# A change to a kernel

A Trainium2 kernel in Tile. Each change is traced through the code before it is run; then its result is given, and at the end why.

## The inputs

From the reference program:

~~~python
D_MODEL = 1024
BATCH = 1
SEQ = 256
DEPTH = 1
N_HEADS = 8
HEAD_DIM = 64
N_KV = 2
GQA = N_HEADS // N_KV
CMP_BLOCK = 32
CMP_STRIDE = 16
SLC_BLOCK = 64
N_SLC = 16
WINDOW = 512
Q_BLOCK = 128
SLC_Q_BLOCK = 64
FORCE_SCORE = 1e4
SCALE = 1.0 / math.sqrt(HEAD_DIM)
CONV_WIDTH = D_MODEL
CONV_K = 3
D_FF = 4 * D_MODEL
EPS = 1e-6
NEG_INF = -1e30
QW = N_HEADS * HEAD_DIM
KVW = N_KV * HEAD_DIM
SPLITS = (QW, KVW, KVW, KVW, KVW, KVW, KVW, 3 * N_HEADS,
          CONV_WIDTH, CONV_WIDTH, CONV_WIDTH, D_MODEL, D_MODEL)
PROJ_WIDTH = sum(SPLITS)
SPLIT_POINTS = tuple(int(v) for v in np.cumsum(SPLITS)[:-1])
N_MEM = 256
CONV_CH = D_MODEL
CONV_WIDTH_2 = 31
HEAD_DIM_2 = D_MODEL // N_HEADS
ATTN_W = N_HEADS * HEAD_DIM_2
IDX_HEADS = 8
IDX_DIM = 64
TOPK_MAX = 256
X_HEADS = 4
X_HEAD_DIM = 128
X_W = X_HEADS * X_HEAD_DIM
D_FF_2 = 4 * D_MODEL
IN_SIZES = (CONV_CH, CONV_CH, ATTN_W, ATTN_W, ATTN_W, IDX_HEADS * IDX_DIM, IDX_DIM, IDX_HEADS, D_MODEL, D_MODEL)
def setup_inputs(seed=0):
    out = dict(first_inputs(seed))
    for name, value in second_inputs(seed + 1).items():
        if name != "x":
            out[name + "_2"] = value
    return out
def setup_inputs(seed=0):
    import zlib
    import numpy as np
    out = dict(_drawn_inputs(seed))
    spreads = {}
    factors = {'q_norm_g': 3.203,
     'k_norm_g': 3.974,
     'cmp_pos_k': 8.0,
     'norm_mix_g_2': 5.628,
     'b_gate_2': 8.0,
     'conv_b_2': 6.58,
     'conv_ln_g_2': 8.0,
     'conv_ln_b_2': 8.0,
     'norm_x_g_2': 8.0,
     'norm_mem_g_2': 8.0,
     'norm_ffn_g_2': 11.317,
     'norm_final_g_2': 8.061}
    for name, (base, spread) in spreads.items():
        noise = np.random.default_rng([zlib.crc32(name.encode()), seed]).standard_normal(out[name].shape)
        drawn = base * np.exp(spread * noise) if base else spread * noise
        out[name] = __import__('jax').numpy.asarray(drawn.astype(out[name].dtype))
    for name, factor in factors.items():
        out[name] = (out[name] * factor).astype(out[name].dtype)
    return out
~~~

## The kernel

This version passes the check below. Parts that the changes do not touch are left out, as marked.

~~~python
from contextlib import ExitStack
import numpy as np
import concourse.bass as bass
import concourse.tile as tile
from concourse import mybir
from concourse._compat import with_exitstack
F32 = mybir.dt.float32
F32R = mybir.dt.float32r
AF = mybir.ActivationFunctionType
ALU = mybir.AluOpType
AX = mybir.AxisListType.X
PE = mybir.EngineType.PE
T = 256
D = 1024
EPS = 1e-6
MASKED = -1e30
PICKED = -3e38
PAR = {}
def _par_layout():
    off = 0
    for name, n in (
        ("norm1", 8), ("norm2", 8), ("mix", 8), ("nx", 8), ("nmem", 8), ("nffn", 8),
        ("conv3", 24), ("conv31", 248), ("convb", 8), ("lng", 8), ("lnb", 8), ("bgate", 16),
        ("qg", 1), ("kg", 3), ("posk", 16), ("posv", 16),
    ):
        PAR[name] = (off, n)
        off += n
    PAR["_"] = (off, 0)
_par_layout()
N_PAR = PAR["_"][0]
CST = {}
def _cst_layout():
    off = 0
    for name, n in (("ident", 128), ("bones", 128), ("dup", 128), ("rep", 128), ("causal", 384), ("ndist", 384), ("biasc", 256), ("vmask", 8), ("rslope", 8)):
        CST[name] = (off, n)
        off += n
    CST["_"] = (off, 0)
_cst_layout()
N_CST = CST["_"][0]
class Split:
    def __init__(self, raw=None):
        self.parts = []
        self.raws = raw
    def raw(self, k):
        return self.raws[k // 4][:, k % 4]
    def add(self, hi, lo, n):
        for i in range(n):
            self.parts.append((hi, lo, i))
    def hi(self, k):
        h, _, i = self.parts[k]
        return h[:, i, :]
    def lo(self, k):
        _, l, i = self.parts[k]
        return l[:, i, :]
class Stream:
    def __init__(self, tc, ctx, wall, wtok, wkiwi, order, ahead):
        self.nc = tc.nc
        self.raw = ctx.enter_context(tc.tile_pool(name="wraw", bufs=RAW_BUFS))
        self.sp = ctx.enter_context(tc.tile_pool(name="wsp", bufs=SPLIT_BUFS))
        self.src = {"main": wall, "nat": wall, "tok": wtok, "kiwi": wkiwi}
        self.order = order
        self.ahead = ahead
        self.count = {"main": 0, "tok": 0, "kiwi": 0}
        self.loaded = 0
        self.ready = []
        self.raws = []
        self.used = 0
    def load(self, pieces=1, between=None):
        if self.loaded >= len(self.order):
            return
        kind = self.order[self.loaded]
# ... lines 72 to 77 left out
        raw = self.raw.tile([128, 2048], F32, name="wr", tag="wr")
# ... lines 79 to 84 left out
    def split(self, between=None):
        if not self.raws:
            return
        kind, raw, n, pieces = self.raws.pop(0)
        if kind == "nat":
            self.ready.append((raw, None))
            return
        hi = self.sp.tile([128, 2048], F32R, name="wh", tag="wh")
        lo = self.sp.tile([128, 2048], F32R, name="wl", tag="wl")
# ... lines 94 to 101 left out
    def next(self):
        while self.loaded < min(len(self.order), self.used + self.ahead + LOAD_AHEAD):
            self.load()
        while len(self.ready) + self.used < min(len(self.order), self.used + self.ahead):
            self.split()
        self.used += 1
        return self.ready.pop(0)
RAW_BUFS = 3
LOAD_AHEAD = 2
NATIVE = ()
SPLIT_BUFS = 3
AHEAD = 3
H_BUFS = 25
CONV_RATE = (1, 1)
CONV_ACT = (2, 3)
WARM = 40
STATS_LAG = 2
URGENT = 400
CONV_URGENT = 0
MANUAL = {PE}
@with_exitstack
def hybrid_conformer_kernel(ctx, tc, stop, dbg, xT, memT, wall, wtok, wkiwi, wcmp, par_d, cst_d, gfin_d, out):
    nc = tc.nc
    V, A, G, P = nc.vector, nc.scalar, nc.gpsimd, nc.tensor
    const = ctx.enter_context(tc.tile_pool(name="const", bufs=1))
    half = ctx.enter_context(tc.tile_pool(name="half", bufs=H_BUFS))
    sm = ctx.enter_context(tc.tile_pool(name="sm", bufs=2))
    psm = ctx.enter_context(tc.tile_pool(name="psm", bufs=4, space=bass.MemoryType.PSUM))
    pss = ctx.enter_context(tc.tile_pool(name="pss", bufs=3, space=bass.MemoryType.PSUM))
    pso = ctx.enter_context(tc.tile_pool(name="pso", bufs=1, space=bass.MemoryType.PSUM))
# ... lines 132 to 134 left out
    W = Stream(tc, ctx, wall, wtok, wkiwi, order, AHEAD)
    def B8(dt=F32, name="a"):
        return [H4(dt, name), H4(dt, name)]
    def at(t, k, n=1):
        h = t[k // 4]
        return h[:, k % 4] if n == 1 else h[:, k % 4:k % 4 + n]
    def H4(dt=F32, name="h"):
        return half.tile([128, 4, T], dt, name=name, tag="H")
    def S(shape, name, bufs=None, dt=F32):
        return sm.tile(shape, dt, name=name, tag=name, bufs=bufs) if bufs else sm.tile(shape, dt, name=name, tag=name)
    def PS(name="s"):
        return pss.tile([128, 512], F32, name=name, tag="s")
    def bc(ap, n):
        return ap.unsqueeze(1).to_broadcast([128, n, ap.shape[-1]])
    def dump(name, ap):
        if dbg is not None and name in dbg:
            nc.sync.dma_start(out=dbg[name], in_=ap)
    def add8(sp, hi, lo):
        for hf in range(2):
            sp.add(hi[hf], lo[hf], 4)
    side = []
    later = []
    def step(g):
        gen, urgent = g
        try:
            if urgent:
                with tc.high_priority(offset=urgent):
                    next(gen)
            else:
                next(gen)
        except StopIteration:
            side.remove(g)
    def pump(n=1):
        for _ in range(n):
            now = [f for k, f in later if k == 0]
            later[:] = [(k - 1, f) for k, f in later if k]
            for f in now:
                f()
            for g in list(side):
                step(g)
    def drain(g):
        while g in side:
            step(g)
    def start(gen, urgent=None):
        side.append((gen, URGENT if urgent is None else urgent))
        return side[-1]
    ALL8 = list(range(8))
    def mm3(ps_ap, wh, wl, xh, xl, first, last):
        P.matmul(out=ps_ap, lhsT=wh, rhs=xh, start=first, stop=False, skip_group_check=True)
        P.matmul(out=ps_ap, lhsT=wh, rhs=xl, start=False, stop=False, skip_group_check=True)
        P.matmul(out=ps_ap, lhsT=wl, rhs=xh, start=False, stop=last, skip_group_check=True)
    class Feat:
        def __init__(self, act, kts, evac, kmajor=False):
            self.act, self.kts, self.evac, self.kmajor = act, kts, evac, kmajor
            self.nch = len(kts) // 4
            self.ps = None
        def chunk(self, c, pumps=True):
            if self.ps is None:
                self.ps = [psm.tile([128, 2, T], F32, name="m", tag="m") for _ in range(2)]
# ... lines 194 to 200 left out
            def one(kk, o):
                k = ks[kk]
                sl = slice(o * 128, o * 128 + 128)
                first = c == 0 and kk == 0 and o % 2 == 0
                last = end and kk == 3
                if wl is None:
                    P.matmul(out=ps[o // 2][:, o % 2], lhsT=wh[:, kk, sl], rhs=act.raw(k), start=first, stop=last, skip_group_check=True)
                else:
                    mm3(ps[o // 2][:, o % 2], wh[:, kk, sl], wl[:, kk, sl], act.hi(k), act.lo(k), first, last)
            if not end or self.kmajor:
                for kk in range(4):
                    for o in range(4):
                        one(kk, o)
                    if kk == 1 and pumps:
                        pump()
                if end:
                    for b in range(2):
                        self.evac(ps[b], 2 * b, 2)
            else:
                for b in range(2):
# ... lines 221 to 223 left out
                    self.evac(ps[b], 2 * b, 2)
                    if b == 0 and pumps:
                        pump()
            if pumps:
                pump()
    class Tok:
        def __init__(self, act, kts, n, evac):
            self.act, self.kts, self.n, self.evac = act, kts, n, evac
            self.nch = len(kts) // 4
            self.ps = None
        def chunk(self, c, pumps=True):
            if self.ps is None:
                self.ps = [psm.tile([128, 512], F32, name="m", tag="m") for _ in range(2)]
# ... lines 237 to 243 left out
            def one(kk, tt):
                k = ks[kk]
                tk = slice(tt * 128, tt * 128 + 128)
                first, last = c == 0 and kk == 0, end and kk == 3
                o = ps[tt][:, :n]
                if wl is None:
                    P.matmul(out=o, lhsT=act.raw(k)[:, tk], rhs=wh[:, kk, :], start=first, stop=last)
                    return
                xh, xl = act.hi(k)[:, tk], act.lo(k)[:, tk]
                P.matmul(out=o, lhsT=xh, rhs=wh[:, kk, :], start=first, stop=False)
                P.matmul(out=o, lhsT=xh, rhs=wl[:, kk, :], start=False, stop=False)
                P.matmul(out=o, lhsT=xl, rhs=wh[:, kk, :], start=False, stop=last)
            if not end:
                for kk in range(4):
                    for tt in range(2):
                        one(kk, tt)
                    if kk == 1 and pumps:
                        pump()
            else:
                for tt in range(2):
                    for kk in range(4):
                        one(kk, tt)
                    self.evac(ps[tt][:, :n], tt)
                    if tt == 0 and pumps:
                        pump()
            if pumps is True:
                pump()
    def prod(gs, pair=False):
        if pair:
            for c in range(gs[0].nch):
                for g in gs:
                    g.chunk(c)
        else:
            for g in gs:
                for c in range(g.nch):
                    g.chunk(c)
    def group(act, kts, evac, kmajor=False):
        prod([Feat(act, kts, evac, kmajor)])
    def tok_group(act, kts, n, evac):
        prod([Tok(act, kts, n, evac)])
    def split_into(hi, lo, src, n, slot0, scale=None):
        h, l = at(hi, slot0, n), at(lo, slot0, n)
        if n == 1:
            src = src[:, 0]
        if scale is None:
            A.activation(out=h, in_=src, func=AF.Copy)
            V.tensor_sub(l, src, h.bitcast(F32))
        else:
            A.activation(out=h, in_=src, func=AF.Copy, scale=scale)
            V.scalar_tensor_tensor(out=l, in0=src, scalar=scale, in1=h.bitcast(F32), op0=ALU.mult, op1=ALU.subtract)
    def split_gain(hi, lo, src, ks, gname):
        o = PAR[gname][0]
        for k in ks:
            g = par[:, o + k:o + k + 1]
            A.activation(out=at(hi, k), in_=at(src, k), func=AF.Copy, scale=g)
            V.scalar_tensor_tensor(out=at(lo, k), in0=at(src, k), scalar=g, in1=at(hi, k).bitcast(F32),
                                   op0=ALU.mult, op1=ALU.subtract)
    def sq_sum(src, name):
        s = S([128, 2, T], "ssum", 1)
        for hf in range(2):
            sq = H4(name="sq")
            A.activation(out=sq, in_=src[hf], func=AF.Square)
            V.tensor_reduce(out=s[:, hf], in_=sq.rearrange("p k t -> p t k"), axis=AX, op=ALU.add)
        return s
    def col_stats(s):
        ps = PS()
        for tt in range(2):
            for hf in range(2):
                P.matmul(out=ps[:, tt:tt + 1], lhsT=s[:, hf, tt * 128:tt * 128 + 128], rhs=ones[:, 0:1],
                         start=(hf == 0), stop=(hf == 1))
        return ps[:, 0:2]
    def rstd_col(ps, n, name):
        ms = S([128, 2], "ms")
        r = const.tile([128, 2], F32, name=name)
        V.tensor_scalar(ms, ps, 1.0 / n, EPS, op0=ALU.mult, op1=ALU.add)
        G.tensor_tensor(r, ms, mhalf[:, 0:2], op=ALU.pow)
        return r
    def rstd_into(r, ps, n):
        ms = S([128, 2], "ms")
        V.tensor_scalar(ms, ps, 1.0 / n, EPS, op0=ALU.mult, op1=ALU.add)
        G.tensor_tensor(r, ms, mhalf[:, 0:2], op=ALU.pow)
    def dump2(name, t):
        if dbg is not None and name in dbg:
            for hf in range(2):
                nc.sync.dma_start(out=dbg[name][:, 4 * hf:4 * hf + 4], in_=t[hf])
    def col_diag(col):
        dg = S([128, 2, 128], "diag")
        for tt in range(2):
            V.tensor_scalar(dg[:, tt], ident, col[:, tt:tt + 1], None, op0=ALU.mult)
        return dg
    def diag_bcast(dg):
        ps = PS()
        for tt in range(2):
            P.matmul(out=ps[:, tt * 128:tt * 128 + 128], lhsT=ones, rhs=dg[:, tt])
        return ps[:, 0:T]
    par = const.tile([128, N_PAR], F32, name="par")
    cst = const.tile([128, N_CST], F32, name="cst")
    ones = const.tile([128, 128], F32, name="ones")
    mhalf = const.tile([128, 24], F32, name="mhalf")
    def C(name):
        o, n = CST[name]
        return cst[:, o:o + n]
# ... lines 346 to 348 left out
    with tc.manual_schedule(engines=MANUAL):
# ... lines 350 to 352 left out
        warm = psm.tile([128, 2, T], F32, name="m", tag="m")
# ... lines 354 to 356 left out
        par0 = const.tile([128, 8], F32, name="par0")
        nc.sync.dma_start(out=par0, in_=par_d[:, 0:8])
        def load_x(c):
            nc.sync.dma_start(out=at(x, c), in_=xT[:, c])
# ... lines 361 to 374 left out
        def split_x(k):
            g = par0[:, k:k + 1]
            A.activation(out=at(xh, k), in_=at(x, k), func=AF.Copy, scale=g)
            V.scalar_tensor_tensor(out=at(xl, k), in0=at(x, k), scalar=g, in1=at(xh, k).bitcast(F32),
                                   op0=ALU.mult, op1=ALU.subtract)
# ... lines 380 to 383 left out
        def norm1_side():
# ... lines 385 to 391 left out
            r2 = const.tile([128, 2], F32, name="r1sq")
            V.tensor_tensor(r2, r, r, op=ALU.mult)
            c1["r2_64"] = const.tile([128, 2], F32, name="r1sq64")
            V.tensor_scalar(c1["r2_64"], r2, 1.0 / 64, None, op0=ALU.mult)
            c1["rh"] = const.tile([128, 2], F32, name="r1h")
# ... lines 397 to 410 left out
        def ev_q(ps, o, n):
            A.activation(out=q[:, o:o + n], in_=ps, func=AF.Copy, scale=par[:, qgo:qgo + 1])
            A.activation(out=sqq[:, o:o + n], in_=ps, func=AF.Square)
# ... lines 414 to 417 left out
        R = h_b[:, 2:4].rearrange("p t (c d) -> p t c d", c=4)
# ... lines 419 to 421 left out
        def ev_k(ps, o, n):
            if o == 2:
                for i in range(2):
                    A.activation(out=kg[:, i], in_=ps[:, i], func=AF.Copy, scale=par[:, kgo + 1 + i:kgo + 2 + i])
                A.activation(out=sqk, in_=ps, func=AF.Square)
                return
            for i in range(2):
                V.tensor_tensor(kcv[:, i].rearrange("p l m -> p m l"), ps[:, i].rearrange("p (m l) -> p m l", l=2),
                                c1["rb"].rearrange("p (m l) -> p m l", l=2), op=ALU.mult)
            for l in range(2):
                for g in range(2):
                    nc.sync.dma_start(out=E[64 * l:64 * l + 64, :, g], in_=kcv[64 * g:64 * g + 64, :, l])
        group(xs, ALL8, ev_k)
        gate = const.tile([128, 2, 24], F32, name="gate")
        def ev_tok(ps, tt):
            A.activation(out=vtok[:, tt], in_=ps[:, 0:256], func=AF.Copy, scale=c1["r"][:, tt:tt + 1])
            A.activation(out=gate[:, tt], in_=ps[:, 256:280], func=AF.Tanh, scale=c1["rh"][:, tt:tt + 1])
            V.tensor_scalar(gate[:, tt], gate[:, tt], 1.0, 0.5, op0=ALU.add, op1=ALU.mult)
        tok_group(xs, ALL8, 280, ev_tok)
        oh, ol = H4(F32R, "oh"), H4(F32R, "ol")
        def attention1():
# ... lines 443 to 449 left out
            ms = const.tile([128, 24], F32, name="msqk")
            co = const.tile([128, 24], F32, name="coqk")
# ... lines 452 to 492 left out
            vc = const.tile([32, 64], F32, name="vc")
            A.activation(out=vc, in_=pv[0:32, 0:64], func=AF.Copy)
            sqc = const.tile([128, 16], F32, name="sqc")
            kcr = const.tile([128, 16], F32, name="kcr")
# ... lines 497 to 505 left out
            msc = const.tile([128, 16], F32, name="msc")
            V.tensor_scalar(msc, pm[:, 0:16], 1.0 / 64, EPS, op0=ALU.mult, op1=ALU.add)
            G.tensor_tensor(msc, msc, mhalf[:, 0:16], op=ALU.pow)
            kcb = const.tile([128, 2, 16], F32, name="kcb")
# ... lines 510 to 519 left out
            sc = const.tile([128, 2, 8, 16], F32, name="sc")
            m16 = const.tile([128, 16], F32, name="m16")
# ... lines 522 to 538 left out
            yield
            ps = PS()
            pct = const.tile([128, 2, 128], F32, name="pct")
            for tt in range(2):
                P.transpose(out=ps[:, tt * 128:tt * 128 + 128], in_=sc[:, tt].rearrange("p c i -> p (c i)"), identity=ident)
            A.activation(out=pct, in_=ps[:, 0:256].rearrange("p (t c) -> p t c", t=2), func=AF.Copy)
            yield
            cs_ = const.tile([128, 2, 8], F32, name="cs_")
            V.tensor_tensor(cs_, rq, bc(C("rslope"), 2), op=ALU.mult)
            chunks = [(tt, j, g) for tt in range(2) for j in range(4) for g in range(2)]
            live = {}
            for n in range(len(chunks) + 3):
                if n < len(chunks):
                    tt, j, g = chunks[n]
                    S_ = 128 * (tt + 1)
                    tk = slice(tt * 128, tt * 128 + 128)
                    rows = slice(64 * g, 64 * g + 64)
                    slope = 2.0 ** -(4 * g + j + 1)
                    ps = PS()
                    psv = ps.rearrange("p (b s) -> p b s", b=2)
                    for br in range(2):
                        P.matmul(out=psv[:, br, 0:S_], lhsT=q[rows, j, tk], rhs=kn[rows, br, 0:S_])
                    pr = S([128, 2, T], "pr", 4)
                    V.scalar_tensor_tensor(out=pr[:, :, 0:S_], in0=psv[:, :, 0:S_], scalar=cs_[:, tt, 2 * j + g:2 * j + g + 1],
                                           in1=bc(ndist[tt], 2), op0=ALU.mult, op1=ALU.add)
                    mx = S([128, 4], "mx", 5)
                    V.tensor_reduce(out=mx[:, 0:2], in_=pr[:, :, 0:S_], axis=AX, op=ALU.max)
                    V.tensor_scalar(mx[:, 0:2], mx[:, 0:2], -slope, None, op0=ALU.mult)
                    for br in range(2):
                        A.activation(out=pr[:, br, 0:S_], in_=pr[:, br, 0:S_], func=AF.Exp, bias=mx[:, br:br + 1], scale=slope,
                                     accum_out=mx[:, 2 + br:3 + br])
                    V.reciprocal(mx[:, 2:4], mx[:, 2:4])
                    V.tensor_tensor(mx[:, 2:4], mx[:, 2:4], gate[:, tt, 8 + 4 * g + j:17 + 4 * g + j:8], op=ALU.mult)
                    for br in range(2):
                        V.tensor_scalar(pr[:, br, 0:S_], pr[:, br, 0:S_], mx[:, 2 + br:3 + br], None, op0=ALU.mult)
                    live[n] = pr
                if 2 <= n < len(chunks) + 2:
                    tt, j, g = chunks[n - 2]
                    nb = tt + 1
                    pr = live.pop(n - 2)
                    ps = PS()
                    psv = ps.rearrange("p (r b t) -> p r b t", r=2, b=2)
                    for br in range(2):
                        for b in range(nb):
                            P.transpose(out=psv[:, br, b], in_=pr[:, br, b * 128:b * 128 + 128], identity=ident)
                    pt = S([128, 2, 2, 128], "pt", 3)
                    A.activation(out=pt[:, :, 0:nb], in_=psv[:, :, 0:nb], func=AF.Copy)
                    live["t", n - 2] = pt
                if n >= 3 and chunks[n - 3][2] == 1:
                    tt, j, _ = chunks[n - 3]
                    nb = tt + 1
                    pts = [live.pop(("t", n - 4)), live.pop(("t", n - 3))]
                    po = pso.tile([128, 512], F32, name="o", tag="o")
                    P.matmul(out=po[:, 0:128], lhsT=vall[:, 2 * j:2 * j + 2].rearrange("p g e -> p (g e)"),
                             rhs=pct[:, tt], start=True, stop=False, skip_group_check=True)
                    for br in range(2):
                        for b in range(nb):
                            for g in range(2):
                                c0 = br * 128 + 64 * g
                                P.matmul(out=po[64 * g:64 * g + 64, 0:128], lhsT=vtok[:, b, c0:c0 + 64], rhs=pts[g][:, br, b],
                                         start=False, stop=(br == 1 and b == nb - 1), skip_group_check=True)
                    tk = slice(tt * 128, tt * 128 + 128)
                    A.activation(out=oh[:, j, tk], in_=po[:, 0:128], func=AF.Copy)
# ... lines 602 to 610 left out
            def ev_c(ps, o, n):
                V.tensor_tensor(cs[:, o:o + n], ps, bc(c1["rb2"], n), op=ALU.mult)
            def ev_x(ps, o, n):
                V.tensor_tensor(cs[:, o:o + n], ps, cs[:, o:o + n], op=ALU.mult)
# ... lines 615 to 634 left out
                def ev_g(ps, o, n):
                    d = dst[hf][:, o:o + n]
                    V.tensor_tensor(d, ps, bc(c1["rb"], n), op=ALU.mult)
                    A.activation(out=d, in_=d, func=AF.Tanh, scale=0.5)
# ... lines 639 to 641 left out
            def ev_bb(ps, o, n):
                V.scalar_tensor_tensor(out=m1[hf][:, o:o + n], in0=tb[hf][:, o:o + n], scalar=1.0, in1=ps,
                                       op0=ALU.add, op1=ALU.mult)
# ... lines 645 to 651 left out
        def ba(hf):
            def ev_ba(ps, o, n):
                a_, m_ = ta[hf][:, o:o + n], m1[hf][:, o:o + n]
                V.scalar_tensor_tensor(out=a_, in0=a_, scalar=1.0, in1=ps, op0=ALU.add, op1=ALU.mult)
                V.tensor_tensor(m_, m_, a_, op=ALU.add)
                split_into(mh, ml, m_, n, 4 * hf + o, scale=0.5)
            return Feat(os_, [0, 1, 2, 3], ev_ba)
        prod([ba(0), ba(1)])
        def residual(act, kts, x, hi, lo, gname, scale_b=None, kmajor=False, pair=True, stats=None):
            def one(hf):
                def ev(ps, o, n):
                    k = 4 * hf + o
                    if scale_b is None:
                        V.tensor_tensor(at(x, k, n), ps, at(x, k, n), op=ALU.add)
                    else:
                        t = S([128, 2, T], "pr", 4)
                        V.tensor_tensor(t, ps, bc(scale_b, n), op=ALU.mult)
                        V.tensor_tensor(at(x, k, n), t, at(x, k, n), op=ALU.add)
                    if hi is not None:
                        split_gain(hi, lo, x, range(k, k + n), gname)
                    if stats is not None:
                        sq = S([128, 2, T], "pr", 4)
                        A.activation(out=sq, in_=at(x, k, n), func=AF.Square)
                        def add_up():
                            for i in range(n):
                                for tt in range(2):
                                    P.matmul(out=stats[:, tt:tt + 1], lhsT=sq[:, i, tt * 128:tt * 128 + 128], rhs=ones[:, 0:1],
                                             start=(k + i + tt == 0), stop=(k + i == 7), skip_group_check=True)
                        later.append((STATS_LAG, add_up))
                return Feat(act, kts, ev, kmajor=kmajor and hf == 0)
            prod([one(0), one(1)], pair=pair)
        fh, fl = B8(F32R, "fh"), B8(F32R, "fl")
        residual(ms_, ALL8, x, fh, fl, "norm2")
        fs = Split()
        add8(fs, fh, fl)
        def ffn_up(act, src, tagr, bcast):
            res = {}
            def norm_side():
# ... lines 690 to 696 left out
                r2 = const.tile([128, 2], F32, name="rsq" + tagr)
# ... lines 698 to 704 left out
                rb = S([128, T], "rb", 4)
                A.activation(out=rb, in_=ps, func=AF.Copy)
                res["b"] = rb
            res["gen"] = start(norm_side())
            hs = Split()
            gs = []
            for g in range(8):
                if g % 2 == 0:
                    cur = [B8(F32R, "hh"), B8(F32R, "hl")]
                    add8(hs, cur[0], cur[1])
                def ev(ps, o, n, g=g, cur=cur):
                    r = S([128, 2, T], "pr", 4)
                    A.activation(out=r, in_=ps, func=AF.Relu)
                    V.tensor_tensor(r, r, r, op=ALU.mult)
                    split_into(cur[0], cur[1], r, n, 4 * (g % 2) + o)
                gs.append(Feat(act, ALL8, ev))
            prod(gs[:2], pair=True)
            prod(gs[2:])
            return hs, res
        hs, res = ffn_up(fs, x, "f1", True)
        drain(res["gen"])
        def load_mem():
            h, l = B8(F32R, "memh"), B8(F32R, "meml")
# ... lines 728 to 730 left out
            def steps():
                for hf in range(2):
                    m = H4(name="mem")
                    nc.sync.dma_start(out=m, in_=memT[:, 4 * hf:4 * hf + 4])
                    yield
                    for k in range(2):
                        split_gain(h, l, [m, m], range(4 * hf + 2 * k, 4 * hf + 2 * k + 2), "nmem")
                        yield
                    if "rmem" not in done:
                        A.activation(out=m, in_=m, func=AF.Square)
                        V.tensor_reduce(out=s[:, hf], in_=m.rearrange("p k t -> p t k"), axis=AX, op=ALU.add)
                        yield
            return sp, steps(), s
        done = set()
        rmem = const.tile([128, 2], F32, name="rmem")
        rmb = S([128, T], "rb", 4)
        def mem_side():
            for _ in range(16):
                yield
            yield from mem_steps
            rstd_into(rmem, col_stats(mem_sum), D)
            done.add("rmem")
            dgm = col_diag(rmem)
            yield
            A.activation(out=rmb, in_=diag_bcast(dgm), func=AF.Copy)
        mems, mem_steps, mem_sum = load_mem()
        msd = start(mem_side())
        st3 = pso.tile([128, 512], F32, name="o", tag="o")
# ... lines 759 to 783 left out
        def ev_km(ps, o, n):
            V.tensor_tensor(km[:, o:o + n], ps, bc(rmb, n), op=ALU.mult)
# ... lines 786 to 790 left out
        q2, k2, v2 = B8(name="q2"), B8(name="k2"), B8(name="v2")
        def probs_T(pr, nb):
            ps = PS()
            psv = ps.rearrange("p (r b t) -> p r b t", r=2, b=2)
            for r in range(2):
                for b in range(nb):
                    P.transpose(out=psv[:, r, b], in_=pr[:, r, b * 128:b * 128 + 128], identity=ident)
            pt = S([128, 2, 2, 128], "pt", 3)
            A.activation(out=pt[:, :, 0:nb], in_=psv[:, :, 0:nb], func=AF.Copy)
            return pt
        def heads_pv(pt, nb, v, h0, hi, lo, tt):
            po = pso.tile([128, 512], F32, name="o", tag="o")
            for r in range(2):
                for b in range(nb):
                    P.matmul(out=po[:, r * 128:r * 128 + 128], lhsT=v(b, h0 + r), rhs=pt[:, r, b],
                             start=(b == 0), stop=(b == nb - 1))
            tk = slice(tt * 128, tt * 128 + 128)
            o = po[:, 0:256].rearrange("p (r t) -> p r t", r=2)
            h, l = at(hi, h0, 2)[:, :, tk], at(lo, h0, 2)[:, :, tk]
            A.activation(out=h, in_=o, func=AF.Copy)
            V.tensor_sub(l, o, h.bitcast(F32))
        def attention2():
            kid = S([128, T], "rb", 4)
            wi = const.tile([128, 2, 8], F32, name="wi")
# ... lines 815 to 820 left out
            acc = [const.tile([128, 128 * (tt + 1)], F32, name=f"acc{tt}") for tt in range(2)]
            yield
            first = [True, True]
            for tt in range(2):
                S_ = 128 * (tt + 1)
                for hh in range(2):
                    for jp in range(2):
                        ps = PS()
                        psv = ps.rearrange("p (b s) -> p b s", b=2)
                        rows = slice(64 * hh, 64 * hh + 64)
                        for jj in range(2):
                            P.matmul(out=psv[:, jj, 0:S_], lhsT=qi[rows, 2 * jp + jj, tt * 128:tt * 128 + 128],
                                     rhs=kid[rows, 0:S_])
                        rl = S([128, 2, T], "pr", 4)
                        A.activation(out=rl[:, :, 0:S_], in_=psv[:, :, 0:S_], func=AF.Relu)
                        for jj in range(2):
                            h = 2 * (2 * jp + jj) + hh
                            V.scalar_tensor_tensor(out=acc[tt], in0=rl[:, jj, 0:S_], scalar=wi[:, tt, h:h + 1],
                                                   in1=causal[tt] if first[tt] else acc[tt], op0=ALU.mult, op1=ALU.add)
                            first[tt] = False
                        yield
            m8 = const.tile([128, 2, 8], F32, name="m8")
            for rnd in range(8):
                for tt in range(2):
                    V.max(out=m8[:, tt], in_=acc[tt])
                    V.match_replace(out=acc[tt], in_to_replace=m8[:, tt], in_values=acc[tt], imm_value=PICKED)
                if rnd % 2:
                    yield
            for tt in range(2):
                V.tensor_scalar(acc[tt], acc[tt], -2e38, MASKED, op0=ALU.is_gt, op1=ALU.mult)
                V.tensor_tensor(acc[tt], acc[tt], causal[tt], op=ALU.add)
            while "qkv" not in done:
                yield
            chunks = [(tt, hp) for hp in range(4) for tt in range(2)]
            live = {}
            for n in range(len(chunks) + 2):
                if n < len(chunks):
                    tt, hp = chunks[n]
                    S_ = 128 * (tt + 1)
                    tk = slice(tt * 128, tt * 128 + 128)
                    ps = PS()
                    psv = ps.rearrange("p (b s) -> p b s", b=2)
                    for r in range(2):
                        P.matmul(out=psv[:, r, 0:S_], lhsT=at(q2, 2 * hp + r)[:, tk], rhs=at(k2, 2 * hp + r)[:, 0:S_])
                    pr = S([128, 2, T], "pr", 4)
                    V.scalar_tensor_tensor(out=pr[:, :, 0:S_], in0=psv[:, :, 0:S_], scalar=128.0 ** -0.5, in1=bc(acc[tt], 2),
                                           op0=ALU.mult, op1=ALU.add)
                    mx = S([128, 4], "mx", 5)
                    V.tensor_reduce(out=mx[:, 0:2], in_=pr[:, :, 0:S_], axis=AX, op=ALU.max)
                    V.tensor_scalar(mx[:, 0:2], mx[:, 0:2], -1.0, None, op0=ALU.mult)
                    for r in range(2):
                        A.activation(out=pr[:, r, 0:S_], in_=pr[:, r, 0:S_], func=AF.Exp, bias=mx[:, r:r + 1],
                                     accum_out=mx[:, 2 + r:3 + r])
                    V.reciprocal(mx[:, 2:4], mx[:, 2:4])
                    for r in range(2):
                        V.tensor_scalar(pr[:, r, 0:S_], pr[:, r, 0:S_], mx[:, 2 + r:3 + r], None, op0=ALU.mult)
                    live[n] = pr
                if 1 <= n <= len(chunks):
                    live["t", n - 1] = probs_T(live.pop(n - 1), chunks[n - 1][0] + 1)
                if n >= 2:
                    tt, hp = chunks[n - 2]
                    heads_pv(live.pop(("t", n - 2)), tt + 1,
                             lambda b, h: v2[b].rearrange("p a c -> p (a c)")[:, 128 * h:128 * h + 128], 2 * hp, ah, al, tt)
                yield
        u, y = B8(name="u"), B8(name="y")
        wco = PAR["conv31"][0]
        w31 = par[:, wco:wco + 248]
        tc.keep_in_program_order(V.tensor_scalar(w31, w31, 0.5, None, op0=ALU.mult))
        bgo = PAR["bgate"][0]
        tc.keep_in_program_order(V.tensor_scalar(par[:, bgo:bgo + 16], par[:, bgo:bgo + 16], 0.5, None, op0=ALU.mult))
        cbo, lgo, lbo = PAR["convb"][0], PAR["lng"][0], PAR["lnb"][0]
        sh, sl_ = B8(F32R, "sh"), B8(F32R, "sl")
        def conv():
# ... lines 894 to 925 left out
            for hf in range(2):
                V.tensor_tensor(y[hf], y[hf], bc(mu, 4), op=ALU.subtract)
                sq = H4(name="sq")
                A.activation(out=sq, in_=y[hf], func=AF.Square)
                sqs.append(sq)
            yield
            ps = PS()[:, 0:2]
# ... lines 933 to 954 left out
        for hf in range(2):
            tg = H4(name="tg")
            def ev_cg(ps, o, n):
                A.activation(out=tg[:, o:o + n], in_=ps, func=AF.Tanh, scale=0.5)
            def ev_ca(ps, o, n):
                V.scalar_tensor_tensor(out=u[hf][:, o:o + n], in0=tg[:, o:o + n], scalar=1.0, in1=ps, op0=ALU.add, op1=ALU.mult)
                if o == 2:
                    done.add(("u", hf))
# ... lines 963 to 967 left out
            def ev_qi(ps, o, n):
                A.activation(out=qi[:, o:o + n], in_=ps, func=AF.Copy)
            group(xs2, ALL8, ev_qi)
            kiwi = S([128, T], "rb", 4)
            ps = psm.tile([128, 2, T], F32, name="m", tag="m")
# ... lines 973 to 981 left out
                def ev_qk(ps, o, n):
                    A.activation(out=dst[hf][:, o:o + n], in_=ps, func=AF.Copy)
                group(xs2, ALL8, ev_qk)
        for hf in range(2):
            def ev_v(ps, tt):
                A.activation(out=v2[tt].rearrange("p a c -> p (a c)")[:, 512 * hf:512 * hf + 512], in_=ps, func=AF.Copy)
# ... lines 988 to 992 left out
                def ev_gate(ps, o, n):
                    for i in range(n):
                        b0 = bgo + 8 * n_ + 4 * hf + o + i
                        A.activation(out=dst[hf][:, o + i], in_=ps[:, i], func=AF.Tanh, scale=0.5, bias=par[:, b0:b0 + 1])
# ... lines 997 to 1000 left out
        def ao(hf):
            def ev_ao(ps, o, n):
                V.scalar_tensor_tensor(out=ga[hf][:, o:o + n], in0=ga[hf][:, o:o + n], scalar=1.0, in1=ps, op0=ALU.add, op1=ALU.mult)
            return Feat(as_, ALL8, ev_ao)
# ... lines 1005 to 1011 left out
        def co_(hf):
            def ev_co(ps, o, n):
                a_, c_ = ga[hf][:, o:o + n], gc[hf][:, o:o + n]
                V.scalar_tensor_tensor(out=c_, in0=c_, scalar=1.0, in1=ps, op0=ALU.add, op1=ALU.mult)
                V.tensor_tensor(a_, a_, c_, op=ALU.add)
                split_into(m2h, m2l, a_, n, 4 * hf + o, scale=0.5)
            return Feat(ss_, ALL8, ev_co)
        prod([co_(0), co_(1)], pair=True)
        x4h, x4l = B8(F32R, "x4h"), B8(F32R, "x4l")
        mems, mem_steps, _ = load_mem()
# ... lines 1022 to 1027 left out
        xsc = const.tile([128, 2], F32, name="xsc")
        def ev_xq(ps, o, n):
            A.activation(out=xq[:, o:o + n], in_=ps, func=AF.Copy)
        def norm4_side():
            s4 = sq_sum(x, "s4")
            for _ in range(3):
                yield
            ps = col_stats(s4)
            r = rstd_col(ps, D, "r4")
            V.tensor_scalar(xsc, r, 128.0 ** -0.5, None, op0=ALU.mult)
# ... lines 1038 to 1040 left out
        def ev_vm(ps, tt):
            A.activation(out=vmf[tt], in_=ps, func=AF.Copy, scale=rmem[:, tt:tt + 1])
# ... lines 1043 to 1049 left out
        def cross():
            chunks = [(tt, hp) for hp in range(2) for tt in range(2)]
            live = {}
            for n, (tt, hp) in enumerate(chunks):
                if n == 2:
                    yield
                tk = slice(tt * 128, tt * 128 + 128)
                ps = PS() if n < 3 else pso.tile([128, 512], F32, name="o", tag="o")
                psv = ps.rearrange("p (b s) -> p b s", b=2)
                for r in range(2):
                    P.matmul(out=psv[:, r], lhsT=xq[:, 2 * hp + r, tk], rhs=km[:, 2 * hp + r])
                mx = S([128, 4], "mx", 5)
                pr = S([128, 2, T], "pr", 4)
                V.tensor_reduce(out=mx[:, 0:2], in_=psv, axis=AX, op=ALU.max)
                V.tensor_scalar(mx[:, 0:2], mx[:, 0:2], xsc[:, tt:tt + 1], -1.0, op0=ALU.mult, op1=ALU.mult)
                for r in range(2):
                    A.activation(out=pr[:, r], in_=psv[:, r], func=AF.Exp, bias=mx[:, r:r + 1], scale=xsc[:, tt:tt + 1],
                                 accum_out=mx[:, 2 + r:3 + r])
                V.reciprocal(mx[:, 2:4], mx[:, 2:4])
                for r in range(2):
                    V.tensor_scalar(pr[:, r], pr[:, r], mx[:, 2 + r:3 + r], None, op0=ALU.mult)
                live[n] = pr
            yield
            for n in range(4):
                tt, hp = chunks[n]
                live["t", n] = probs_T(live.pop(n), 2)
                if n % 2:
                    for i in (n - 1, n):
                        heads_pv(live.pop(("t", i)), 2, lambda b, h: vmf[b][:, 128 * h:128 * h + 128], 2 * hp, ch_, cl_, chunks[i][0])
        cr = start(cross())
        pump()
# ... lines 1081 to 1092 left out
        def to_tokens():
            for _ in range(8):
                yield
            for tt in range(2):
                for q_ in range(2):
                    yield
                    ps = PS()
                    for i in range(4):
                        P.transpose(out=ps[:, 128 * i:128 * i + 128], in_=at(x, 4 * q_ + i)[:, tt * 128:tt * 128 + 128],
                                    identity=ident)
                    A.activation(out=x5t[tt][:, 2 * q_:2 * q_ + 2].rearrange("p a c -> p (a c)"), in_=ps, func=AF.Copy)
        tt_ = start(to_tokens())
        hs, res = ffn_up(f2, x, "f2", False)
        drain(res["gen"])
        drain(tt_)
        ssq = const.tile([128, 2, 2], F32, name="ssq")
        rf = const.tile([128, 2], F32, name="rf")
        flat = [t.rearrange("p a c -> p (a c)") for t in x5t]
        gf = gfin.rearrange("p a c -> p (a c)")
        for hf in range(2):
            sl = slice(512 * hf, 512 * hf + 512)
            def ev_fin(ps, tt):
                V.scalar_tensor_tensor(out=flat[tt][:, sl], in0=ps, scalar=res["col"][:, tt:tt + 1], in1=flat[tt][:, sl],
                                       op0=ALU.mult, op1=ALU.add)
                sq = S([128, 2, T], "pr", 4).rearrange("p a c -> p (a c)")
                A.activation(out=sq, in_=flat[tt][:, sl], func=AF.Square, accum_out=ssq[:, tt, hf:hf + 1])
                if hf == 1:
                    r = rf[:, tt:tt + 1]
                    V.tensor_tensor(r, ssq[:, tt, 0:1], ssq[:, tt, 1:2], op=ALU.add)
                    V.tensor_scalar(r, r, 1.0 / D, EPS, op0=ALU.mult, op1=ALU.add)
                    G.tensor_tensor(r, r, mhalf[:, 0:1], op=ALU.pow)
                    for c in range(2):
                        cl = slice(512 * c, 512 * c + 512)
                        V.scalar_tensor_tensor(out=flat[tt][:, cl], in0=flat[tt][:, cl], scalar=r, in1=gf[:, cl],
                                               op0=ALU.mult, op1=ALU.mult)
                        nc.sync.dma_start(out=out[tt, :, cl], in_=flat[tt][:, cl])
            tok_group(hs, list(range(32)), 512, ev_fin)
def _units(w, pairs=0):
    K, N = w.shape
    g = w.reshape(K // 512, 4, 128, N // 512, 512).transpose(3, 0, 2, 1, 4).reshape(N // 512, K // 512, 128, 2048)
    a = g[:2 * pairs].reshape(pairs, 2, K // 512, 128, 2048).transpose(0, 2, 1, 3, 4)
    return np.concatenate([a.reshape(-1, 128, 2048), g[2 * pairs:].reshape(-1, 128, 2048)])
def _feat(v):
    return v.reshape(-1, 128).T
# ... lines 1137 to 1181 left out
def _constants():
    c = np.zeros((128, N_CST), np.float32)
    def put(name, v):
        o, n = CST[name]
        c[:, o:o + n] = v.reshape(128, n)
# ... lines 1187 to 1196 left out
    put("rslope", np.tile(np.stack([2.0 ** (4 * g + j + 1) for j in range(4) for g in range(2)]), (128, 1)))
# ... lines 1198 to 1206 left out
_INS = ["xT", "memT", "wall", "wtok", "wkiwi", "wcmp", "par", "cst", "gfin"]
def kernel(**inputs):
# ... lines 1209 to 1213 left out
    for name in _INS:
        a = np.ascontiguousarray(packed[name])
        arrays[f"in_{name}_dram"] = a
        args.append(nc.dram_tensor(f"in_{name}_dram", a.shape, mybir.dt.from_np(a.dtype), kind="ExternalInput").ap())
    args.append(nc.dram_tensor("out_0_dram", (2, 128, D), F32, kind="ExternalOutput").ap())
# ... lines 1219 to 1223 left out
~~~

## The check

Each version is built for the chip and then run in the instruction-level simulator with its race detector on. The run must end, and the outputs must be finite and agree with the reference within bounds. A version can fail by a data race, a semaphore race, a deadlock, NaN or inf, wrong values, a read of memory that it has not written, or a refusal by the build. The simulator fills memory that was never written with NaN and refuses most reads of bytes that still belong to an earlier tile. Tile gives a tile its slot at its first write; tiles of one tag take their slots in the order in which the code first writes them, while other ready work may be reordered; a deadlock over slots is found when the kernel is built. The race detector takes semaphore waits and drains, with what follows from them, as order. Queue order serves between TensorE's matmuls and transposes, except in the row-tile case below; on another engine it does not order a compute instruction's write after an earlier compute instruction's read, whatever the distance. It also counts as data races, when nothing orders them, two engines on one PSUM bank and 32-partition quadrant, reads included; two matmuls from different row tiles of one tiling mode into one bank and quadrant; and two Pool instructions in which different Q7 cores both read or both write the same 16 partitions, the cores being counted from each operand's start partition. A wait on an engine's compute instruction covers its earlier compute instructions. Most reads of SBUF or PSUM bytes last written under another tensor's name are refused, padding included.

## Change 1, to the kernel above

~~~diff
--- before.py
+++ after.py
@@ -115,6 +115,9 @@
 CONV_RATE = (1, 1)
 CONV_ACT = (2, 3)
 WARM = 40
+LAG = 2
+LAG2 = 2
+PR_BUFS = 5
 STATS_LAG = 2
 URGENT = 400
 CONV_URGENT = 0
@@ -547,7 +550,7 @@
             V.tensor_tensor(cs_, rq, bc(C("rslope"), 2), op=ALU.mult)
             chunks = [(tt, j, g) for tt in range(2) for j in range(4) for g in range(2)]
             live = {}
-            for n in range(len(chunks) + 3):
+            for n in range(len(chunks) + LAG + 1):
                 if n < len(chunks):
                     tt, j, g = chunks[n]
                     S_ = 128 * (tt + 1)
@@ -558,7 +561,7 @@
                     psv = ps.rearrange("p (b s) -> p b s", b=2)
                     for br in range(2):
                         P.matmul(out=psv[:, br, 0:S_], lhsT=q[rows, j, tk], rhs=kn[rows, br, 0:S_])
-                    pr = S([128, 2, T], "pr", 4)
+                    pr = S([128, 2, T], "pr", PR_BUFS)
                     V.scalar_tensor_tensor(out=pr[:, :, 0:S_], in0=psv[:, :, 0:S_], scalar=cs_[:, tt, 2 * j + g:2 * j + g + 1],
                                            in1=bc(ndist[tt], 2), op0=ALU.mult, op1=ALU.add)
                     mx = S([128, 4], "mx", 5)
@@ -572,10 +575,11 @@
                     for br in range(2):
                         V.tensor_scalar(pr[:, br, 0:S_], pr[:, br, 0:S_], mx[:, 2 + br:3 + br], None, op0=ALU.mult)
                     live[n] = pr
-                if 2 <= n < len(chunks) + 2:
-                    tt, j, g = chunks[n - 2]
+                m = n - LAG
+                if 0 <= m < len(chunks):
+                    tt, j, g = chunks[m]
                     nb = tt + 1
-                    pr = live.pop(n - 2)
+                    pr = live.pop(m)
                     ps = PS()
                     psv = ps.rearrange("p (r b t) -> p r b t", r=2, b=2)
                     for br in range(2):
@@ -583,11 +587,12 @@
                             P.transpose(out=psv[:, br, b], in_=pr[:, br, b * 128:b * 128 + 128], identity=ident)
                     pt = S([128, 2, 2, 128], "pt", 3)
                     A.activation(out=pt[:, :, 0:nb], in_=psv[:, :, 0:nb], func=AF.Copy)
-                    live["t", n - 2] = pt
-                if n >= 3 and chunks[n - 3][2] == 1:
-                    tt, j, _ = chunks[n - 3]
+                    live["t", m] = pt
+                m = n - LAG - 1
+                if m >= 0 and chunks[m][2] == 1:
+                    tt, j, _ = chunks[m]
                     nb = tt + 1
-                    pts = [live.pop(("t", n - 4)), live.pop(("t", n - 3))]
+                    pts = [live.pop(("t", m - 1)), live.pop(("t", m))]
                     po = pso.tile([128, 512], F32, name="o", tag="o")
                     P.matmul(out=po[:, 0:128], lhsT=vall[:, 2 * j:2 * j + 2].rearrange("p g e -> p (g e)"),
                              rhs=pct[:, tt], start=True, stop=False, skip_group_check=True)
@@ -664,13 +669,13 @@
                     if scale_b is None:
                         V.tensor_tensor(at(x, k, n), ps, at(x, k, n), op=ALU.add)
                     else:
-                        t = S([128, 2, T], "pr", 4)
+                        t = S([128, 2, T], "pr", PR_BUFS)
                         V.tensor_tensor(t, ps, bc(scale_b, n), op=ALU.mult)
                         V.tensor_tensor(at(x, k, n), t, at(x, k, n), op=ALU.add)
                     if hi is not None:
                         split_gain(hi, lo, x, range(k, k + n), gname)
                     if stats is not None:
-                        sq = S([128, 2, T], "pr", 4)
+                        sq = S([128, 2, T], "pr", PR_BUFS)
                         A.activation(out=sq, in_=at(x, k, n), func=AF.Square)
                         def add_up():
                             for i in range(n):
@@ -713,7 +718,7 @@
                     cur = [B8(F32R, "hh"), B8(F32R, "hl")]
                     add8(hs, cur[0], cur[1])
                 def ev(ps, o, n, g=g, cur=cur):
-                    r = S([128, 2, T], "pr", 4)
+                    r = S([128, 2, T], "pr", PR_BUFS)
                     A.activation(out=r, in_=ps, func=AF.Relu)
                     V.tensor_tensor(r, r, r, op=ALU.mult)
                     split_into(cur[0], cur[1], r, n, 4 * (g % 2) + o)
@@ -831,7 +836,7 @@
                         for jj in range(2):
                             P.matmul(out=psv[:, jj, 0:S_], lhsT=qi[rows, 2 * jp + jj, tt * 128:tt * 128 + 128],
                                      rhs=kid[rows, 0:S_])
-                        rl = S([128, 2, T], "pr", 4)
+                        rl = S([128, 2, T], "pr", PR_BUFS)
                         A.activation(out=rl[:, :, 0:S_], in_=psv[:, :, 0:S_], func=AF.Relu)
                         for jj in range(2):
                             h = 2 * (2 * jp + jj) + hh
@@ -853,7 +858,7 @@
                 yield
             chunks = [(tt, hp) for hp in range(4) for tt in range(2)]
             live = {}
-            for n in range(len(chunks) + 2):
+            for n in range(len(chunks) + LAG2 + 1):
                 if n < len(chunks):
                     tt, hp = chunks[n]
                     S_ = 128 * (tt + 1)
@@ -862,7 +867,7 @@
                     psv = ps.rearrange("p (b s) -> p b s", b=2)
                     for r in range(2):
                         P.matmul(out=psv[:, r, 0:S_], lhsT=at(q2, 2 * hp + r)[:, tk], rhs=at(k2, 2 * hp + r)[:, 0:S_])
-                    pr = S([128, 2, T], "pr", 4)
+                    pr = S([128, 2, T], "pr", PR_BUFS)
                     V.scalar_tensor_tensor(out=pr[:, :, 0:S_], in0=psv[:, :, 0:S_], scalar=128.0 ** -0.5, in1=bc(acc[tt], 2),
                                            op0=ALU.mult, op1=ALU.add)
                     mx = S([128, 4], "mx", 5)
@@ -875,11 +880,13 @@
                     for r in range(2):
                         V.tensor_scalar(pr[:, r, 0:S_], pr[:, r, 0:S_], mx[:, 2 + r:3 + r], None, op0=ALU.mult)
                     live[n] = pr
-                if 1 <= n <= len(chunks):
-                    live["t", n - 1] = probs_T(live.pop(n - 1), chunks[n - 1][0] + 1)
-                if n >= 2:
-                    tt, hp = chunks[n - 2]
-                    heads_pv(live.pop(("t", n - 2)), tt + 1,
+                m = n - LAG2
+                if 0 <= m < len(chunks):
+                    live["t", m] = probs_T(live.pop(m), chunks[m][0] + 1)
+                m = n - LAG2 - 1
+                if m >= 0:
+                    tt, hp = chunks[m]
+                    heads_pv(live.pop(("t", m)), tt + 1,
                              lambda b, h: v2[b].rearrange("p a c -> p (a c)")[:, 128 * h:128 * h + 128], 2 * hp, ah, al, tt)
                 yield
         u, y = B8(name="u"), B8(name="y")
@@ -1059,7 +1066,7 @@
                 for r in range(2):
                     P.matmul(out=psv[:, r], lhsT=xq[:, 2 * hp + r, tk], rhs=km[:, 2 * hp + r])
                 mx = S([128, 4], "mx", 5)
-                pr = S([128, 2, T], "pr", 4)
+                pr = S([128, 2, T], "pr", PR_BUFS)
                 V.tensor_reduce(out=mx[:, 0:2], in_=psv, axis=AX, op=ALU.max)
                 V.tensor_scalar(mx[:, 0:2], mx[:, 0:2], xsc[:, tt:tt + 1], -1.0, op0=ALU.mult, op1=ALU.mult)
                 for r in range(2):
@@ -1114,7 +1121,7 @@
             def ev_fin(ps, tt):
                 V.scalar_tensor_tensor(out=flat[tt][:, sl], in0=ps, scalar=res["col"][:, tt:tt + 1], in1=flat[tt][:, sl],
                                        op0=ALU.mult, op1=ALU.add)
-                sq = S([128, 2, T], "pr", 4).rearrange("p a c -> p (a c)")
+                sq = S([128, 2, T], "pr", PR_BUFS).rearrange("p a c -> p (a c)")
                 A.activation(out=sq, in_=flat[tt][:, sl], func=AF.Square, accum_out=ssq[:, tt, hf:hf + 1])
                 if hf == 1:
                     r = rf[:, tt:tt + 1]
~~~

### Trace

1. The hunks in order.
 - Constants: adds `LAG = 2`, `LAG2 = 2`, `PR_BUFS = 5`.
 - attention1: the trip count, the transpose index and the PV index are written with `LAG`. Tags: "pr", "mx", "s", "pt", "o".
 - `residual`, `ffn_up`, the index scores of attention2, `cross` and `ev_fin`: the depth of tag "pr" goes from 4 to 5.
 - attention2 main loop: the trip count goes from `len(chunks) + 2` to `len(chunks) + LAG2 + 1`. The transposes move from n-1 to n-2 and the PV step from n-2 to n-3. "pr" gets 5 slots.

2. attention1 indices. Is anything shifted? There are 16 chunks. The range was 16 + 3 = 19 and is now 16 + 2 + 1 = 19.
 - n=0 and n=1: m is -2 and -1, so no transpose.
 - n=2: m=0, pops `live[0]`.
 - n=3: transposes chunk 1, then `m = n - LAG - 1` = 0 has g=0 and is skipped.
 - n=4: m=1 has g=1 and pops ("t",0) and ("t",1), as `n - 4` and `n - 3` did.
 - n=17: transposes 15. n=18: m=16 is not below 16, then PV takes m=15 and pops 14 and 15.
 The second condition has no upper bound, but m is at most 15. The order is the old one, instruction for instruction.

3. attention2 indices. There are 8 chunks, so the range is 8 + 2 + 1 = 11.
 - n=0, 1: only scores.
 - n=2: scores 2, `probs_T(live.pop(0), ...)`; m=-1 gives no PV.
 - n=3: scores 3, transposes 1, PV of 0.
 - n=7: scores 7, transposes 5, PV of 4.
 - n=9: transposes 7, PV of 6. n=10: m=8 skips the transpose, PV of 7.
 Every `live` entry is put once and popped once. `chunks[m]` supplies both tt and hp for the same entry, so the widths `tt + 1` match.

4. Can the longer lag lock the "pr" slots? At trip n the new `pr` is written while n-1 and n-2 still wait for their transposes, so three are held. The slot of n-5 was last read by transposes written at n-3, ahead on PE. "pt": `probs_T` of n-2 is written before PV of n-3, two held out of 3. "mx": its last reader is the `tensor_scalar` of its own trip, 5 slots. "s": scores are read by V in the same trip and transposes by A. "o": one slot, filled and evacuated within `heads_pv`. No wait points to an instruction written later, so no cycle over slots shows.

5. The generator now has one more yield. The lines that drain attention2 before `ao(hf)` reads `as_` are left out. `drain` itself loops `while g in side`, which would absorb any count. Nothing is concluded from the unseen lines.

6. The depth of "pr" is the one change that uses memory. `sm.tile(shape, dt, name=name, tag=name, bufs=bufs)` with [128, 2, 256] F32 is 2048 B per partition, so 4 to 5 slots adds 2048 B. Does that fit? The Trainium skill's SBUF page gives 224 KiB active per partition, less 16 KiB of DMA-descriptor scratch, about 208 KiB. The large pools:
 - `half`: H_BUFS 25 × 4 × 256 × 4 = 25 × 4096 = 102400.
 - `wraw`: RAW_BUFS 3 × 2048 × 4 = 24576.
 - `wsp`: tags "wh" and "wl", 3 slots of 8192 each = 49152.
 Together 176128, leaving about 36,700. The total is close enough to need bytes.

7. `sm`, printed tags only, after the change:
 - ssum 1 × 2048 = 2048; diag 2 × 1024 = 2048.
 - pr 5 × 2048 = 10240; pt 3 × 2048 = 6144; rb 4 × 1024 = 4096.
 - mx 5 × 16 = 80 unpadded; ms 2 × 8 = 16.
 Sum 24672. Before the change it was 22624. Left after: about 12,000.

8. `const`, one slot each, printed tiles only:
 - cst: 512 + 384 + 384 + 256 + 16 = 1552 columns = 6208 B.
 - par: 48 + 24 + 248 + 8 + 8 + 8 + 16 + 1 + 3 + 16 + 16 = 396 columns = 1584 B.
 - ones 512, mhalf 96, par0 32. Running: 8432.
 - vc 256, sqc 64, kcr 64, msc 64, kcb 128, sc 1024, m16 64, pct 1024, cs_ 64 = 2752. Running: 11184.
 - gate 192, msqk 96, coqk 96, wi 64, m8 64 = 512. Running: 11696.
 - acc0 512 and acc1 1024 = 1536. Running: 13232.
 This exceeds the room left by about 1,200 B, without the many small tiles (r1sq, r1sq64, r1h, rmem, xsc, ssq, rf and others), without padding and without tiles on omitted lines.

9. Does the same count agree with the version that passes? 176128 + 22624 + 13232 = 211984, below about 208 KiB by some 800 B. The small [128, 2] tiles, a dozen or so of at most some 32 B each, still fit there. The old kernel fills the memory almost exactly, so a further 2048 B gives 214032 and goes over. Could a tile be counted twice? `const` is opened once and stays open through `ctx`, and the names acc0, acc1, sc, pct and vc are distinct. `half` shares the single tag "H", already counted once. `wsp` and `wraw` are also entered into the same `ctx`, so no pool closes to give its space back.

10. The remaining places. The "pr" tiles in `residual`, `ffn_up`, `cross` and `ev_fin` keep shape and dtype, so the slot size stays at 2048 B and all uses agree on 5. The new names are module constants defined before the kernel is called. No operand or engine changes.

11. Weighing. The re-indexing of both attention loops closes in steps 2 to 4. The extra slot takes the printed pools to 214032 B per partition against about 208 KiB, and this is met while the kernel is built, before any run. The remaining doubt is the exact limit that the allocator applies, stated only as approximately 208 KiB; the old version's near-exact fill speaks for it. The forecast is a refusal for lack of SBUF space.

Verdict before the run: the build refuses it (chance of passing: 8 in 100).

### Result

The version was refused by the build.

~~~text
ValueError: Not enough space for pool "wsp" with 48 kb per partition, max_allocated=0 in MemoryType.SB. There was 46.15625 kb per partition left
  Pool allocated at kernel.py:59
  line 1227, in kernel: hybrid_conformer_kernel(tc, None, None, *args)
~~~

## Trying a fix

Step 11, on the totals of steps 6 to 9, found it: "wsp" asks 48 kb, 46.15625 are left, so 1888 B are missing. The fifth "pr" slot costs 2048 B. `PR_BUFS = 5` is the fault; both lags need only four slots.

~~~diff
--- before.py
+++ after.py
@@ -118,5 +118,5 @@
 LAG = 2
 LAG2 = 2
-PR_BUFS = 5
+PR_BUFS = 4
 STATS_LAG = 2
 URGENT = 400
~~~

Four slots return 2048 B, so 48.15625 kb stand before "wsp", 160 B more than it needs. `LAG2 = 2` stays: at trip n three "pr" tiles are live, and the slot of n-4 was last read by transposes written at n-2. attention1 already ran so with four. The remaining risk is another "pr" tile interleaved with attention2 from a left-out line, or the extra trip meeting a left-out drain; both look unlikely. Chance of passing: 92 in 100.

The patched version passed the check.

The pass confirms that the fifth slot was the whole shortage and that four "pr" slots carry `LAG = 2` and `LAG2 = 2`; it was not run on a chip. The patch cures the fault for the check and gives up the fifth slot, so the depth hunks change nothing in effect. One "H" slot, 4096 B, would also make room; no printed run tests that. The forecast's words on left-out lines were a guess.

## Why change 1 failed

The rule comes from the message: the pools open together must fit in the partition together, and the pool that finds no room is refused, whichever pool grew. A slot's size comes from the code. Before the change the literal 4 in every `S([128, 2, T], "pr", 4)` kept the total just inside the limit; "wsp" itself is unchanged by the change.

On a chip. The build refuses this version, so no program exists and nothing reaches a chip.

The trace in hindsight. The forecast was right. Steps 6 to 9 decided it, by a byte count that put the old kernel just under the limit and the new one over it. Their sums hold on a recount.

The trace found about 1,200 B over from printed tiles, and the message shows 1888 B. If the limit is about 212,800 B, the uncounted tiles, with any padding, take about 700 B. Step 9 held that the small tiles "still fit there"; the message settles it. The pass of the patched version also bears out the indices of steps 2 and 3, since both lags remain in it. Step 4 argued for five slots; with four, the transposes that last read the reused slot are those of trip n-2, still written earlier.

To carry over. When a change adds a slot to a tag in a kernel whose pools nearly fill SBUF, multiply the bytes per partition of the tag's largest tile by the added slots and compare that with the room left over all pools open together, since the pool that is refused may be one that the change did not touch.
